# A change to a kernel

A Trainium2 kernel in raw Bass. Each change is traced through the code before it is run; then its result is given, and at the end why.

## The inputs

From the reference program:

~~~python
D_MODEL = 1024
BATCH = 1
SEQ = 512
DEPTH = 2
DEC_BATCH = 8
DEC_SEQ = 4
PAST_LEN = 2048
PAGE_SIZE = 128
NSA_HEADS = 8
NSA_KV_HEADS = 2
NSA_GROUP = NSA_HEADS // NSA_KV_HEADS
NSA_HD = 64
CMP_LEN = 32
CMP_STRIDE = 16
CMP_HIDDEN = 128
SEL_LEN = 64
N_SEL = 8
WINDOW = 512
Q_BLOCK = 128
ROPE_DIMS = NSA_HD // 4
ROPE_THETA = 500000.0
ML_HEADS = 4
ML_HD = 128
ML_W = ML_HEADS * ML_HD
ML_CHUNK = 64
CONV_W = 4
XA_HEADS = 4
XA_HD = 64
N_MEM = 256
D_FF = 4 * D_MODEL
EPS = 1e-6
NSA_Q_W = NSA_HEADS * NSA_HD
NSA_KV_W = 6 * NSA_KV_HEADS * NSA_HD
NSA_G_W = 3 * NSA_HEADS
COL_SPLITS = (NSA_Q_W, NSA_KV_W, NSA_G_W, 2 * ML_W, ML_W, ML_W, 2 * ML_HEADS)
IN_W = sum(COL_SPLITS)
MIX_W = NSA_Q_W + ML_W
kernel_name = 'nsa_mlstm_hymba_decode_step'
~~~

The reference program's inputs, by name, type and shape:

~~~text
x_prompt: float32 [1, 512, 1024]
x_sample: float32 [8, 4, 1024]
mem_prompt: float32 [1, 256, 1024]
cache_nsa_kv: float32 [160, 128, 2, 4, 2, 64]
cache_win_kv: float32 [2, 8, 512, 2, 2, 64]
cache_mem_kv: float32 [2, 8, 256, 2, 4, 64]
state_mlstm_C: float32 [2, 8, 4, 128, 128]
state_mlstm_n: float32 [2, 8, 4, 128]
state_mlstm_m: float32 [2, 8, 4]
state_conv: float32 [2, 8, 3, 1024]
page_table: int32 [8, 16]
norm_mix_g: float32 [2, 1024]
w_in: float32 [2, 1024, 3360]
nsa_qn_g: float32 [2, 64]
nsa_kn_g: float32 [2, 3, 64]
cmp_pos: float32 [2, 2, 32, 64]
cmp_w1: float32 [2, 2, 2048, 128]
cmp_w2: float32 [2, 2, 128, 64]
ml_conv_w: float32 [2, 4, 1024]
ml_conv_b: float32 [2, 1024]
ml_gate_b: float32 [2, 8]
ml_hn_g: float32 [2, 128]
w_out: float32 [2, 1024, 1024]
norm_xa_g: float32 [2, 1024]
norm_mem_g: float32 [2, 1024]
xa_wq: float32 [2, 1024, 256]
xa_wkv: float32 [2, 1024, 512]
xa_qn_g: float32 [2, 64]
xa_kn_g: float32 [2, 64]
xa_wo: float32 [2, 256, 1024]
norm_mlp_g: float32 [2, 1024]
mlp_w1: float32 [2, 1024, 4096]
mlp_w2: float32 [2, 4096, 1024]
~~~

## The kernel

This version passes the check below. Parts that the changes do not touch are left out, as marked.

~~~python
from contextlib import ExitStack
import numpy as np
import concourse.bass as bass
from concourse import mybir
F32 = mybir.dt.float32
I32 = mybir.dt.int32
ALU = mybir.AluOpType
ACT = mybir.ActivationFunctionType
AX = mybir.AxisListType
P = 128
D = 1024
KT = D // P
SEQ, DB, DS = 512, 8, 4
NS = DB * DS
TP = SEQ // P
TT = TP + 1
TOK = SEQ + NS
# ... lines 18 to 21 left out
HEADS, G, HG, HD = 8, 2, 4, 64
# ... lines 23 to 37 left out
ZQ, ZK, ZV, ZO, ZG, ZI = 0, 512, 1280, 1280 + MH * MV, 1792 + MH * MV, 1816 + MH * MV
# ... lines 39 to 58 left out
CH_AT = {}
# ... lines 60 to 70 left out
SLOT_AT = {1: 0, 0: 4224, 2: 8320, 3: 12416}
RING_W = 16512
POS_AT = 4096
LAST_AT = 4608
# ... lines 75 to 78 left out
SLOT, ORDER = dict(RING), [n for n, _ in RING]
FIRST_LOADS, SECOND_LOADS = ORDER[:ORDER.index("w1_1")], ORDER[ORDER.index("w1_1"):]
def slot_users():
    before, last = {}, {}
    for n in ORDER:
        before[n] = last.get(SLOT[n])
# ... lines 85 to 90 left out
class Stage:
    def __init__(self):
        self.parts = {}
# ... lines 94 to 99 left out
def build(nc, din, dout, staged):
    before = slot_users()
    with ExitStack() as ctx:
# ... lines 103 to 130 left out
        ps = ctx.enter_context(nc.psum_tensor("ps", [P, 8, 512], F32))
# ... lines 132 to 136 left out
        ropf = arena[:, _o:_o + KT * TOK]
        qkf = arena[:, _o + KT * TOK:_o + 2 * KT * TOK]
# ... lines 139 to 142 left out
        ident = cs("id")
# ... lines 144 to 168 left out
        def slot(n):
            at = LAST_AT if n == f"u{DB - 1}" else SLOT_AT[SLOT[n]]
# ... lines 171 to 178 left out
        class Chain:
            def __init__(self, done):
                self.done, self.count = done, 0
            def __call__(self, eng):
                def link(ins):
                    self.count += 1
                    ins.then_inc(self.done, 1)
                    eng.wait_ge(self.done, self.count)
# ... lines 187 to 249 left out
        def fill_ring(sp, l, loads):
            for n in loads:
# ... lines 252 to 268 left out
                if n in CH_AT:
                    at, w = CH_AT[n]
# ... lines 271 to 294 left out
        def load_ahead(sp, l, n, arrives):
            w, at = CH_AT[n][1], {"in4": 0, "qk0": CH_AT["in4"][1]}[n]
# ... lines 297 to 341 left out
        def projection_stage(stage, units, needs, norm, padding, after):
# ... lines 343 to 345 left out
            nth, cnt, steps = [], {"a": 0, "d": 0}, []
# ... lines 347 to 406 left out
        class TileNorm:
            def __init__(self, name, order, banks, gain_ready=None):
                self.squares, self.root, self.rows_ok, self.turned, self.out_a, self.out_d = [sem(f"{name}_{n}") for n in
                    ("squares", "root", "rows_ready", "turned", "copied_a", "copied_d")]
                self.order, self.gain_ready = order, gain_ready
                self.half = [ps[:, b, :].rearrange("p (k t) -> p k t", k=4) for b in banks]
# ... lines 413 to 437 left out
            def copy_a(self, act, n):
                t = self.order[n]
                act.wait_ge(self.turned, 2 * n + 1)
                nc.scalar.copy(hT[:, 0:4, t * P:t * P + P], self.half[0]).then_inc(self.out_a, 1)
# ... lines 442 to 468 left out
        def head_squares(link, v, c, tiles, scratch):
# ... lines 470 to 472 left out
            at = c + h * tiles.start
# ... lines 474 to 650 left out
        class Compression:
            PARTS = 6
            def __init__(self):
                self.prod, self.even_out, self.sums_ok, self.odd_ok, self.even_ok, self.hid_ok = [sem(f"compress_{n}") for n in
                    ("products", "even_copied", "pairs_added", "odd_ready", "even_ready", "hidden_ready")]
                self.pr2, self.ev2, self.weights_ok = [sem(f"compress_{n}") for n in ("outputs", "evicted", "weights_added")]
                self.xhid_ok, self.xpr2, self.xev2 = [sem(f"pcmp_{n}") for n in ("hidden_ready", "outputs", "evicted")]
                self.w1 = slot("cmpw").rearrange("p (k h j n) -> p k h j n", k=2, h=2, j=8)
                self.wsum = ring[:, WSUM_AT:WSUM_AT + 2048].rearrange("p (k j n) -> p k j n", k=2, j=8)
                self.w2 = pr("w2").rearrange("p (k d) -> p k d", k=2)
                self.hid = hTf[:, 3584:3584 + 8 * NC_S].rearrange("p (k b g c) -> p k b g c", k=2, b=2, g=G)
                self.xhid = hTf[:, 4896:4896 + 4 * NC_P].rearrange("p (k g c) -> p k g c", k=2, g=G)
                self.even, self.odd = hTf[:, 4608:4896], ropf[:, 3784:4072]
                self.part = 0
                read_at.update({f"u{u}": (self.prod, 3 * u + 3) for u in range(DB)})
                read_at["cmpw"] = read_at["cst"] = (self.prod, 3 * DB)
            def span(self, u):
                at, main, n = {0: (0, 0, 33), 1: (POS_AT, 8, 33), 6: (0, 0, 36), 7: (LAST_AT, 0, 36)}.get(
                    u, (SLOT_AT[1 - u % 2], 0, 32))
                return at, main, n
            def pages(self, u, j, odd, main=False):
                at, skip, n = self.span(u)
                if main and u < 2:
                    at, n = at + 16 * skip, 32
# ... lines 675 to 736 left out
            def take_even(self, act, u):
# ... lines 738 to 741 left out
                nc.scalar.copy(self.even[:, 0:n], ps[:, 5, 0:n]).then_inc(self.even_out, 1)
# ... lines 743 to 761 left out
            def add_pairs(self, dve, u):
                at, skip, n = self.span(u)
                if u < 2:
                    at, n = at + 16 * skip, 32
# ... lines 766 to 770 left out
            def take_odd(self, dve, link, u):
# ... lines 772 to 779 left out
                if u < 2:
                    dve.wait_ge(self.odd_ok, u + 1)
                    at = (256, 1)[u]
# ... lines 783 to 814 left out
        def mlstm_gates(l):
# ... lines 816 to 862 left out
            def scan_rows(dve, link):
# ... lines 864 to 882 left out
                nc.vector.tensor_tensor(n4(av), m3.to_broadcast([MH, DB, DS]), s4(grow), ALU.subtract).then_inc(ex, 1)
# ... lines 884 to 900 left out
        def prompt_mlstm(l, comp):
            gb, s_ok, kt, num, c_ok, w_ok, e_ok, p_ok, kw_ok, h_ok, cc_ok = [sem(f"mlp_{n}") for n in
# ... lines 903 to 905 left out
            def Pb(h, st, a, b):
                o = 1280 * (h % 2) + PB_AT[st] - P * st
                return hTf[:, o + a:o + b]
# ... lines 909 to 964 left out
            def _(act):
                link = act_chain(act)
                def exponent(h, st):
                    act.wait_ge(w_ok, 5 * h + st + 1)
                    w = W(TP * h + st)[:, st * P:SEQ]
                    nc.scalar.activation(w, w, ACT.Exp, scale=-1.0).then_inc(e_ok, 1)
                def state_weights(h):
                    act.wait_ge(w_ok, 5 * h + 5)
                    nc.scalar.activation(wpcol[:, h, :], wpcol[:, h, :], ACT.Exp).then_inc(e_ok, 1)
# ... lines 974 to 1001 left out
            def _(dve):
# ... lines 1003 to 1009 left out
                def probabilities(h, st):
                    u = TP * h + st
                    dve.wait_ge(e_ok, 5 * h + st + 1)
# ... lines 1013 to 1029 left out
                for h in range(MH):
# ... lines 1031 to 1035 left out
                    dve.wait_ge(e_ok, 5 * h + 5)
# ... lines 1037 to 1071 left out
        def sample_mlstm(l, comp):
# ... lines 1073 to 1077 left out
            kw, pT, tmp, decB, qm = (ropf[0:NS, 2592:2720], ropf[0:NS, 2720:2752], ropf[0:NS, 2752:2881],
# ... lines 1079 to 1086 left out
            def _(pe):
                pe.wait_ge(n_ld, 16)
                v = z[0:NS, TP, :]
                for h in range(MH):
# ... lines 1091 to 1097 left out
                    nc.tensor.transpose(ps[0:NS, 1, 128:256], qkT[:, MH + h, SEQ:TOK], ident).then_inc(gb, 1)
# ... lines 1099 to 1146 left out
            def _(dve):
                link = dve_chain(dve)
                dve.wait_ge(n_ld, 16)
                for h in range(MH):
# ... lines 1151 to 1159 left out
                    nc.vector.tensor_tensor(
                        vm, z[0:NS, TP, ZV + MV * h:ZV + MV * h + MD].rearrange("p (o d) -> p o d", o=1)
                        .to_broadcast([NS, DB, MD]),
                        oh.rearrange("p (b o) -> p b o", o=1).to_broadcast([NS, DB, MD]), ALU.mult).then_inc(dv, 1)
                    dve.wait_ge(ia, h + 1)
                    link(nc.vector.tensor_scalar(tmp, inter, ascol[:, h:h + 1], None, ALU.mult))
                    nc.vector.tensor_tensor(tmp, chunk, tmp, ALU.add).then_inc(taken, 1)
# ... lines 1167 to 1209 left out
        def prep_stage(l):
            tp, ea, ed = sem("prep_turned"), sem("prep_copied_a"), sem("prep_copied_d")
            heads_of = lambda t: ps[:, 3 * (t % 2), :]
# ... lines 1213 to 1237 left out
            def _(act):
                link = act_chain(act)
                act.wait_ge(cst_st[0], 32)
                for t in range(TT):
# ... lines 1242 to 1247 left out
                    nc.scalar.copy(o, i).then_inc(ea, 1)
# ... lines 1249 to 1259 left out
        def tile_attention(stage, l, units, outs, between):
            s_ok, mx, e_ok, scaled, pt, ptc, o_ok, o_used = [sem(f"{stage}_{n}") for n in
                ("scores", "maxima", "exponentials", "probs_scaled", "probs_turned", "probs_copied", "outputs", "outputs_read")]
            Pb = lambda u: hTf[:, 512 * (u % 6):512 * (u % 6) + 512]
            PT = lambda u: hTf[:, 3072 + 512 * (u % 4):3584 + 512 * (u % 4)]
            st = lambda u, c: stat[:, 8 * (u % 8) + c:8 * (u % 8) + c + 1]
            N = len(units)
            block = new_stage()
            @block.tensor
            def _(pe):
                def scores(u):
                    q, k, n = units[u][0:3]
                    if u >= 3:
                        pe.wait_ge(e_ok, u - 2)
                    nc.tensor.matmul(ps[:, u % 3, 0:n], q, k, start=True, stop=True).then_inc(s_ok, 1)
                def turn(u):
                    n = units[u][2]
                    pe.wait_ge(scaled, u + 1)
# ... lines 1278 to 1281 left out
                    ins.then_inc(pt, 1)
                def values(u):
                    pe.wait_ge(ptc, u + 2)
                    pair = u // 2
                    if pair >= 2:
                        pe.wait_ge(o_used, pair - 1)
# ... lines 1288 to 1303 left out
            def _(act):
                def copied(u):
                    act.wait_ge(pt, u + 1)
# ... lines 1307 to 1309 left out
                    nc.scalar.copy(PT(u)[:, 0:n], ps[:, 3 + u % 2, 0:n]).then_inc(ptc, 1)
                for u in range(N + 8):
                    if u < N:
                        n = units[u][2]
                        act.wait_ge(mx, u + 1)
                        if u >= 6:
                            act.wait_ge(pt, u - 5)
                        nc.scalar.activation(Pb(u)[:, 0:n], ps[:, u % 3, 0:n], ACT.Exp, bias=st(u, 0),
                                             accum_out=st(u, 1)).then_inc(e_ok, 1)
# ... lines 1319 to 1322 left out
            def _(dve):
                link = dve_chain(dve)
                def scale(u):
                    n = units[u][2]
                    dve.wait_ge(e_ok, u + 1)
                    link(nc.vector.reciprocal(st(u, 2), st(u, 1)))
                    p = Pb(u)[:, 0:n]
                    nc.vector.tensor_scalar(p, p, st(u, 2), None, ALU.mult).then_inc(scaled, 1)
                def output(pair):
                    dve.wait_ge(o_ok, pair + 1)
                    nc.vector.tensor_copy(outs[pair], ps[:, 5 + pair % 2, 0:P]).then_inc(o_used, 1)
# ... lines 1334 to 1343 left out
        def prompt_attention(l, comp):
            s_ok, shifted, r_ok, e_ok, pt, ptc, o_ok, o_used = [sem(f"pc_{n}") for n in
# ... lines 1346 to 1349 left out
            zg = z[:, :, ZG:ZG + 24].rearrange("p t (h r) -> p t h r", r=3)
# ... lines 1351 to 1353 left out
            def _(pe):
                def scores(t):
                    if t:
                        pe.wait_ge(shifted, t)
                    for h in range(HEADS):
                        g, hg = h % G, h // G
# ... lines 1360 to 1363 left out
                def turn(t):
# ... lines 1365 to 1369 left out
                    ins.then_inc(pt, 1)
                def values(t):
                    pe.wait_ge(ptc, 2 * t + 2)
                    if t:
                        pe.wait_ge(o_used, t)
                    for h in range(HEADS):
                        g, hg = h % G, h // G
# ... lines 1377 to 1401 left out
            def _(act):
                def exponential(t):
                    act.wait_ge(shifted, t + 1)
                    nc.scalar.activation(E(t), E(t), ACT.Exp).then_inc(e_ok, 1)
                def copies(t):
                    act.wait_ge(pt, t + 1)
                    if t >= 2:
                        act.wait_ge(o_ok, t - 1)
                    for i in range(2):
                        nc.scalar.copy(eT(t)[:, 4 * i:4 * i + 4, :],
                                       ps[0:n, 1 + i, :].rearrange("p (h t) -> p h t", h=4)).then_inc(ptc, 1)
                def output(t):
                    act.wait_ge(o_ok, t + 1)
                    nc.scalar.copy(z[:, t, ZQ:ZQ + 512], ps[:, 3, :]).then_inc(o_used, 1)
# ... lines 1416 to 1434 left out
            def _(dve):
                link = dve_chain(dve)
                bc = lambda a: a.rearrange("p (h o) -> p h o", o=1).to_broadcast([P, HEADS, n])
                def shift(t):
                    e, top_ = E(t), stat[:, 32 * (t % 2):32 * (t % 2) + 8]
                    dve.wait_ge(s_ok, t + 1)
                    if t >= 2:
                        dve.wait_ge(pt, t - 1)
                    ma = cs("cma")[:, n * t:n * t + n].rearrange("p (o c) -> p o c", o=1).to_broadcast([P, HG, n])
                    for g in range(G):
                        src = scores_of(g).rearrange("p (h c) -> p h c", h=HG)
                        link(nc.vector.tensor_tensor(e[:, g:HEADS:G, :], src, ma, ALU.add))
                    link(nc.vector.tensor_reduce(top_, e, AX.X, ALU.max))
                    nc.vector.tensor_tensor(e, e, bc(top_), ALU.subtract).then_inc(shifted, 1)
                def gated_rows(t):
                    e, st = E(t), lambda i: stat[:, 32 * (t % 2) + 8 * i:32 * (t % 2) + 8 * i + 8]
                    mm = cs("cmm")[:, n * t:n * t + n].rearrange("p (o c) -> p o c", o=1).to_broadcast([P, HEADS, n])
                    dve.wait_ge(e_ok, t + 1)
# ... lines 1453 to 1455 left out
                    link(nc.vector.reciprocal(st(2), st(1)))
                    link(nc.vector.tensor_tensor(st(3), st(2), zg[:, t, :, 0], ALU.mult))
                    nc.vector.tensor_tensor(e, e, bc(st(3)), ALU.mult).then_inc(r_ok, 1)
                def head_rows(first, last):
                    for t, h in [(t, h) for t in range(TT) for h in range(MH)][first:last]:
# ... lines 1461 to 1469 left out
                comp.finish_even(dve, DB - 2)
                comp.take_prompt_keys(dve)
                shift(0)
                comp.add_pairs(dve, DB - 1)
                shift(1)
                gated_rows(0)
                comp.take_odd(dve, link, DB - 1)
                comp.evict(dve, DB - 2)
                gated_rows(1)
                shift(2)
                comp.finish_even(dve, DB - 1)
                gated_rows(2)
                shift(3)
                comp.take_prompt_values(dve)
                gated_rows(3)
                comp.evict(dve, DB - 1)
        s_sel, s_win, s_cmp = qkf[:, 0:PAST + NS], qkf[:, 2080:2080 + WIN + NS], qkf[:, 2624:2752]
        imp, rep, top, impc = qkf[:, 2752:2785], qkf[:, 2786:2819], qkf[:, 2820:2828], qkf[:, 2828:2956]
        oT = qkf[:, 3000:3384].rearrange("p (r h t) -> p r h t", r=3, h=HG)
        qblk = qkf[:, 3400:3656].rearrange("p (b r) -> p b r", b=DB)
        pT = hTf[:, 0:23 * P].rearrange("p (i r) -> p i r", i=23)
        class Samples:
# ... lines 1492 to 1498 stand in the diff
                self.use, self.reader, count = {}, [], {"a": 0, "d": 0}
                def add(name, reader):
                    self.use[name] = len(self.reader)
                    count[reader] += 1
                    self.reader.append((reader, count[reader]))
                for p in range(steps):
                    for hb in range(2):
# ... lines 1506 to 1513 stand in the diff
                    read_at[f"win{hb}"] = (self.wr, self.use[hb, 5] + 1)
                self.keyT = [gain[:, P * i:P * i + P] for i in range(7)]
                self.keyT += [z[:, i // 4, ZV + P * (i % 4):ZV + P * (i % 4) + P] for i in range(16)]
                self.orow = qkf[:, 3656:3656 + 3 * P]
                self.rows = [slice(32 * b4, 32 * b4 + 32) for b4 in range(4)]
            def bank(self, hb, k):
                return ps[:, 6 + self.use[hb, k] % 2, :]
            def st(self, hb, c, w=1):
                return stat[:, 40 + 20 * hb + c:40 + 20 * hb + c + w]
            def was_read(self, eng, hb, k):
                r, n = self.reader[self.use[hb, k]]
                eng.wait_ge(self.rd[r], n)
            def bank_free(self, pe, hb, k):
                if self.use[hb, k] >= 2:
                    r, n = self.reader[self.use[hb, k] - 2]
                    pe.wait_ge(self.rd[r], n)
            def written(self, eng, hb, k):
                eng.wait_ge(self.wr, self.use[hb, k] + 1)
            def new_scores(self, pe, hb):
                pe.wait_ge(self.q_ok, 1)
                self.bank_free(pe, hb, 0)
                o = self.bank(hb, 0)
# ... lines 1536 to 1541 left out
                ins.then_inc(self.wr, 1)
            def window_scores(self, pe, hb):
                arrived(pe, f"win{hb}")
                self.bank_free(pe, hb, 1)
# ... lines 1546 to 1548 left out
                ins.then_inc(self.wr, 1)
            def importance(self, pe, hb):
                pe.wait_ge(self.pc_ok, hb + 1)
                self.bank_free(pe, hb, 2)
                nc.tensor.matmul(self.bank(hb, 2)[:, 0:NC_S], cs("grp"), s_cmp[:, 0:NC_S], start=True,
                                 stop=True).then_inc(self.wr, 1)
            def turn(self, pe, hb, k, tiles):
                self.bank_free(pe, hb, k)
                pe.wait_ge(self.ex, 3 * hb + (2 if k < 10 else 3))
                for i, (src, n) in enumerate(tiles):
                    ins = nc.tensor.transpose(self.bank(hb, k)[0:n, P * i:P * i + P], src, ident)
                ins.then_inc(self.wr, 1)
# ... lines 1561 to 1567 left out
            def cmp_window_values(self, pe, hb):
                self.bank_free(pe, hb, 5)
                self.was_read(pe, hb, 3)
                self.was_read(pe, hb, 4)
# ... lines 1572 to 1584 left out
                ins.then_inc(self.wr, 1)
            def key_scores(self, pe, hb, c):
# ... lines 1587 to 1589 left out
                self.bank_free(pe, hb, 6 + c)
# ... lines 1591 to 1594 left out
                ins.then_inc(self.wr, 1)
            def selected_values(self, pe, hb):
                self.bank_free(pe, hb, 15)
                for k in (12, 13, 14):
                    self.was_read(pe, hb, k)
# ... lines 1600 to 1611 left out
                ins.then_inc(self.wr, 1)
            def turn_outputs(self, pe, hb):
# ... lines 1614 to 1617 left out
                ins.then_inc(self.wr, 1)
# ... lines 1619 to 1622 left out
            def copy_cmp_window(self, act, link, hb):
                self.written(act, hb, 3)
                link(nc.scalar.copy(self.keyT[0][0:NC_S, :], self.bank(hb, 3)[0:NC_S, 0:P]))
                nc.scalar.copy(gain[:, P:4 * P], self.bank(hb, 3)[:, P:4 * P]).then_inc(self.rd["a"], 1)
            def copy_window_end(self, dve, link, hb):
                self.written(dve, hb, 4)
                link(nc.vector.tensor_copy(self.keyT[4], self.bank(hb, 4)[:, 0:P]))
                nc.vector.tensor_copy(self.keyT[5][0:NS, :], self.bank(hb, 4)[0:NS, P:2 * P]).then_inc(self.rd["d"], 1)
            def copy_selected(self, eng, hb, i):
                self.written(eng, hb, 10 + i)
                src = self.bank(hb, 10 + i)
                if i == 4:
                    nc.vector.tensor_copy(self.keyT[6][0:NS, :], src[0:NS, 0:P]).then_inc(self.rd["d"], 1)
                elif i % 2 == 0:
                    nc.scalar.copy(z[:, i, ZV:ZV + 512], src).then_inc(self.rd["a"], 1)
                else:
                    nc.vector.tensor_copy(z[:, i, ZV:ZV + 512], src).then_inc(self.rd["d"], 1)
            def queries(self, dve, link):
                link(nc.vector.memset(qblk, 0.0))
                for g in range(G):
                    for hg in range(HG):
                        p = slice(64 * g, 64 * g + 64)
                        c = 16 * g + 4 * hg
                        link(nc.vector.tensor_copy(qblk[p, :, c:c + 4],
                                                   qT[p, hg, SEQ:TOK].rearrange("p (b t) -> p b t", b=DB)))
                nc.vector.memset(impc[:, 127:128], 0.0).then_inc(self.q_ok, 1)
            def take_new_scores(self, dve, link, hb):
                src, new = self.bank(hb, 0), cs("new")[:, 32 * hb:32 * hb + 32]
                self.written(dve, hb, 0)
# ... lines 1652 to 1654 left out
                nc.vector.tensor_tensor(s_sel[:, PAST:], src[:, 160:192], new, ALU.add).then_inc(self.rd["d"], 1)
            def cmp_probabilities(self, dve, link, hb):
                dve.wait_ge(self.ex, 3 * hb + 1)
                link(nc.vector.reciprocal(self.st(hb, 2), self.st(hb, 1)))
                nc.vector.tensor_scalar(s_cmp[:, 0:NC_S], s_cmp[:, 0:NC_S], self.st(hb, 2), None,
                                        ALU.mult).then_inc(self.pc_ok, 1)
            def take_window_scores(self, dve, link, hb):
                src = self.bank(hb, 1)
                self.written(dve, hb, 1)
                link(nc.vector.tensor_copy(s_win[:, 4:WIN], src[:, 4:WIN]))
                nc.vector.tensor_tensor(s_win[:, 0:4], src[:, 0:4], cs("low"), ALU.add).then_inc(self.rd["d"], 1)
                self.was_read(dve, hb, 1)
                nc.vector.tensor_reduce(self.st(hb, 4), s_win, AX.X, ALU.max, negate=True).then_inc(self.mx, 1)
            def select_blocks(self, dve, link, hb):
                self.written(dve, hb, 2)
                nc.vector.tensor_copy(impc[:, 0:NC_S], self.bank(hb, 2)[:, 0:NC_S]).then_inc(self.rd["d"], 1)
                self.was_read(dve, hb, 2)
# ... lines 1672 to 1680 left out
            def take_cmp_window_outputs(self, dve, link, hb):
                self.written(dve, hb, 5)
                dve.wait_ge(self.ex, 3 * hb + 2)
                link(nc.vector.reciprocal(self.st(hb, 6), self.st(hb, 5)))
                link(nc.vector.tensor_copy(self.orow[:, 0:P], self.bank(hb, 5)[:, 0:P]))
                nc.vector.tensor_scalar(self.orow[:, P:2 * P], self.bank(hb, 5)[:, P:2 * P], self.st(hb, 6), None,
                                        ALU.mult).then_inc(self.rd["d"], 1)
            def take_key_scores(self, dve, link, hb, c):
                self.written(dve, hb, 6 + c)
                quarter = s_sel[:, c * 512:c * 512 + 512]
                per_block = rep[:, 8 * c:8 * c + 8].rearrange("p (s i) -> p s i", i=1).to_broadcast([P, 8, SELB])
                nc.vector.tensor_tensor(quarter.rearrange("p (s i) -> p s i", s=8),
                                        self.bank(hb, 6 + c).rearrange("p (s i) -> p s i", s=8), per_block,
                                        ALU.add).then_inc(self.rd["d"], 1)
                self.was_read(dve, hb, 6 + c)
# ... lines 1696 to 1699 left out
            def take_selected_outputs(self, dve, link, hb):
                self.written(dve, hb, 15)
                dve.wait_ge(self.ex, 3 * hb + 3)
                link(nc.vector.reciprocal(self.st(hb, 10), self.st(hb, 9)))
                nc.vector.tensor_scalar(self.orow[:, 2 * P:3 * P], self.bank(hb, 15)[:, 0:P], self.st(hb, 10), None,
                                        ALU.mult).then_inc(self.rd["d"], 1)
            def take_turned_outputs(self, dve, link, hb):
                self.written(dve, hb, 16)
                for r, at in enumerate((0, 256, 128)):
                    for g in range(G):
                        p = slice(64 * g, 64 * g + 64)
                        src = self.bank(hb, 16)[p, at:at + P].rearrange("p (b g h t) -> p g h b t", b=4, g=G, h=HG)[:, g]
                        ins = nc.vector.tensor_copy(
                            oT[p, r, :, 16 * hb:16 * hb + 16].rearrange("p h (b t) -> p h b t", b=4), src)
                        ins.then_inc(self.rd["d"], 1) if (r, g) == (2, G - 1) else link(ins)
        def attention(l):
            s_ok, mx, e_ok, f_ok, pt, ptc, v_ok, o_used = [sem(f"att_{n}") for n in
                ("scores", "maxima", "exponentials", "factors", "probs_turned", "probs_copied", "values", "outputs_read")]
            N = TP * HG * 2
            n_of = lambda p: (TP - p // (2 * HG)) * P
            heads_of = lambda p: (TP - 1 - p // (2 * HG), p // 2 % HG, p % 2)
            halves = lambda p: 1 if n_of(p) <= 256 else 2
            turns = lambda p: sum(halves(i) for i in range(p))
            S = lambda p: ps[:, 2 * (p % 2):2 * (p % 2) + 2, :]
            PTB, OB = ps[:, 4, :], ps[:, 5, :]
            Pb = lambda p, g: hTf[:, 1024 * (p % 3) + 512 * g:1024 * (p % 3) + 512 * g + n_of(p)]
            PT = lambda p: hTf[:, 3072 + 1024 * (p % 2):3072 + 1024 * (p % 2) + 2 * n_of(p)]
# ... lines 1727 to 1738 stand in the diff
                def scores(p):
                    t, hg, r = heads_of(p)
                    kT = (kselT, kwinT)[r]
                    if p >= 2:
                        pe.wait_ge(e_ok, 2 * p - 2)
                    for g in range(G):
                        nc.tensor.matmul(S(p)[:, g, 0:n_of(p)], qT[64 * g:64 * g + 64, hg, t * P:t * P + P],
# ... lines 1746 to 1781 stand in the diff
                    if 2 <= p < N + 2:
                        turn(p - 2, 0)
                    for hb in range(2):
                        s, late = p - FIRST[hb], LATE[hb]
                        if s == 0:
                            samples.new_scores(pe, hb)
                        if s == 1:
                            samples.window_scores(pe, hb)
                        if s == 2:
                            samples.importance(pe, hb)
                        if s == 3:
                            samples.turn_cmp_window(pe, hb)
                        if s == 4:
                            samples.turn_window_end(pe, hb)
                        if s == 5:
                            samples.cmp_window_values(pe, hb)
                        for c in range(4):
                            if s == late + 6 + c // 2:
                                samples.key_scores(pe, hb, c)
                        for i in range(5):
                            if s == late + 9 + i // 2:
                                samples.turn_selected(pe, hb, i)
                        if s == late + 12:
                            samples.selected_values(pe, hb)
                        if s == late + 13:
# ... lines 1807 to 1814 stand in the diff
            def _(act):
                link = act_chain(act)
                def exponential(p, g):
                    act.wait_ge(mx, p + 1)
                    if p >= 3:
                        act.wait_ge(pt, turns(p - 2))
                    nc.scalar.activation(Pb(p, g), S(p)[:, g, 0:n_of(p)], ACT.Exp, bias=top(p, g),
                                         accum_out=total(p, g)).then_inc(e_ok, 1)
                def copied(p, part):
                    n = n_of(p)
                    if p >= 2:
                        act.wait_ge(v_ok, p - 1)
                    act.wait_ge(pt, turns(p) + part + 1)
                    if halves(p) == 1:
                        nc.scalar.copy(PT(p), PTB[:, 0:2 * n]).then_inc(ptc, 1)
                    else:
                        nc.scalar.copy(PT(p)[:, n * part:n * part + n], PTB[:, 0:n]).then_inc(ptc, 1)
                for p in range(STEPS):
                    if 2 <= p < N + 2:
                        copied(p - 2, 0)
                    if p < N:
                        exponential(p, 0)
                    if 2 <= p < N + 2 and halves(p - 2) == 2:
                        copied(p - 2, 1)
                    if p < N:
                        exponential(p, 1)
                    for hb in range(2):
                        s, late = p - FIRST[hb], LATE[hb]
                        if s == 0:
                            samples.exponentials(act, hb, 0)
                        if s == 1:
                            samples.exponentials(act, hb, 1)
                        if s == 3:
                            samples.copy_cmp_window(act, link, hb)
                        if s == late + 8:
                            samples.exponentials(act, hb, 2)
# ... lines 1851 to 1862 stand in the diff
            def _(dve):
                link = dve_chain(dve)
                def maxima(p):
                    n = n_of(p)
                    dve.wait_ge(s_ok, 2 * p + 2)
# ... lines 1868 to 1899 stand in the diff
                            samples.take_new_scores(dve, link, hb)
                        if s == 1:
                            samples.cmp_probabilities(dve, link, hb)
                            samples.take_window_scores(dve, link, hb)
                        if s == 2:
                            samples.select_blocks(dve, link, hb)
                        if s == 4:
                            samples.copy_window_end(dve, link, hb)
                        if s == 5:
                            samples.take_cmp_window_outputs(dve, link, hb)
                        for c in range(4):
                            if s == late + 6 + c // 2:
                                samples.take_key_scores(dve, link, hb, c)
                        for i in (1, 3, 4):
                            if s == late + 9 + i // 2:
                                samples.copy_selected(dve, hb, i)
                        if s == late + 12:
                            samples.take_selected_outputs(dve, link, hb)
                        if s == late + 13:
                            samples.take_turned_outputs(dve, link, hb)
        A = lambda a, n: arena[:, a:a + n]
        memx = A(TT * ZW, 2048).rearrange("p (t w) -> p t w", t=MT)
        zm = A(512, 1024).rearrange("p (t w) -> p t w", t=MT)
        kmT = A(ZW + 512, 512).rearrange("p (e m) -> p e m", e=2)
        memT = [A((2 + t) * ZW + 512, D).rearrange("p (k m) -> p k m", k=KT) for t in range(MT)]
        msq = qkf[:, 0:D]
# ... lines 1926 to 1937 left out
        def head_factors(link, view, g, c):
            t, h, w = view.shape[1], view.shape[2], view.shape[3]
            link(nc.vector.reciprocal(stat[:, 80 + c:80 + c + t * h], stat[:, 80 + c:80 + c + t * h]))
            r = stat[:, 80 + c:80 + c + t * h].rearrange("p (t h o) -> p t h o", t=t, o=1)
            link(nc.vector.tensor_tensor(view, view, r.to_broadcast([P, t, h, w]), ALU.mult))
            gg = g.rearrange("p (a b w) -> p a b w", a=1, b=1).to_broadcast([P, t, h, w])
# ... lines 1944 to 1946 left out
        def cross_attention(l):
# ... lines 1948 to 1954 left out
            def pe_between(pe, u):
                for hb in range(2):
# ... lines 1957 to 1968 left out
                    if s == 3:
                        pe.wait_ge(pn, hb + 1)
                        for i in range(2):
                            ins = nc.tensor.transpose(bank[:, i * P:i * P + P], sx[:, i * P:i * P + P], ident)
# ... lines 1973 to 2030 left out
        def mlp_hidden(l, arena_stored, norm):
# ... lines 2032 to 2053 left out
            def bank(s, m):
                return ps[:, (7 * s + IN_ORDER.index(m)) % 8, 0:W2]
# ... lines 2056 to 2083 left out
            def _(act):
                arena_stored(act)
                link = act_chain(act)
                def copy_first(s):
                    act.wait_ge(m_ok[1], s + 1)
                    nc.scalar.copy(C(s, 1, 1), bank(s, 1)).then_inc(c1, 1)
                def copy_fifth(s):
                    act.wait_ge(m_ok[5], s + 1)
                    nc.scalar.copy(C(s, 2, 2), bank(s, 5)).then_inc(c5, 1)
# ... lines 2093 to 2157 left out
        def mlp_out(l, used):
# ... lines 2159 to 2236 left out
            def _(act):
# ... lines 2238 to 2241 left out
                for h in range(2):
# ... lines 2243 to 2247 left out
                    nc.scalar.copy(U, both(1)).then_inc(freed[1], 1)
# ... lines 2249 to 2252 left out
                    nc.scalar.copy(V5, both(5)).then_inc(freed[5], 1)
# ... lines 2254 to 2262 left out
            def _(dve):
# ... lines 2264 to 2279 left out
                def add_half(h):
# ... lines 2281 to 2285 left out
                    samples = sum_groups(x[0:NS, TP, 512 * h:512 * h + 512], 512, onto=True)
                    if h:
                        dve.wait_ge(smp, 2)
                        samples(link, nc.vector, ps[:, 7, :]).then_inc(tiles_out, 1)
# ... lines 2290 to 2320 left out
                    samples(link, nc.vector, ps[:, 7, :]).then_inc(smp_out, 1)
# ... lines 2322 to 2373 left out
        def output_projection(l, norm, used):
# ... lines 2375 to 2471 left out
            def _(act):
# ... lines 2473 to 2487 left out
                for t in range(MT):
                    act.wait_ge(tp, t + 1)
                    nc.scalar.copy(memT[t][:, 0:4, :], turned(t, 0)).then_inc(ea, 1)
                load_gain(act, l, 1)
                for t in range(MT):
                    act.wait_ge(kv, t + 1)
                    nc.scalar.copy(zm[:, t, :], ps[:, 6 + t, :]).then_inc(kv_ok, 1)
# ... lines 2495 to 2509 left out
            def _(dve):
# ... lines 2511 to 2518 left out
                zg = z[0:NS, TP, ZG:ZG + 24].rearrange("p (h r) -> p h r", r=3)
                out = z[0:NS, TP, ZQ:ZQ + 512].rearrange("p (h d) -> p h d", h=HEADS)
                tmp = qkf[0:NS, 1024:1536].rearrange("p (h d) -> p h d", h=HEADS)
                for r in range(3):
# ... lines 2523 to 2525 left out
                    nc.vector.tensor_tensor(tmp if r else out, src, gt, ALU.mult).then_inc(own_done, 1)
# ... lines 2527 to 2529 left out
                nc.vector.tensor_tensor(out, out, tmp, ALU.add).then_inc(own_done, 1)
# ... lines 2531 to 2557 left out
        def cross_queries(l, norm):
# ... lines 2559 to 2593 left out
            def _(act):
                def copy(i):
                    act.wait_ge(prod, i + 1)
                    act.wait_ge(ev, i)
                    nc.scalar.copy(zx[:, order[i], :], bank(i)).then_inc(ev, 1)
# ... lines 2599 to 2612 left out
            def _(dve):
# ... lines 2614 to 2618 left out
                def factors(i):
                    dve.wait_ge(root, i + 1)
                    head_factors(link, heads(order[i]), pr("xq"), 40 + XH * order[i]).then_inc(q_ok, 1)
# ... lines 2622 to 2735 left out
        _, first_norm = new_group()
        with nc.Fori(0, DEPTH) as l:
# ... lines 2738 to 2747 left out
            held, first = new_group()
# ... lines 2749 to 2907 left out
~~~

## The check

Each version is built for the chip and then run in the instruction-level simulator with its race detector on. The run must end, and the outputs must be finite and agree with the reference within bounds. A version can fail by a data race, a semaphore race, a deadlock, NaN or inf, wrong values, a read of memory that it has not written, or a refusal by the build. The simulator fills memory that was never written with NaN and refuses most reads of bytes that still belong to an earlier tile. The race detector takes semaphore waits and drains, with what follows from them, as order. Queue order serves between TensorE's matmuls and transposes, except in the row-tile case below; on another engine it does not order a compute instruction's write after an earlier compute instruction's read, whatever the distance. It also counts as data races, when nothing orders them, two engines on one PSUM bank and 32-partition quadrant, reads included; two matmuls from different row tiles of one tiling mode into one bank and quadrant; and two Pool instructions in which different Q7 cores both read or both write the same 16 partitions, the cores being counted from each operand's start partition. A wait on an engine's compute instruction covers its earlier compute instructions. Most reads of SBUF or PSUM bytes last written under another tensor's name are refused, padding included.

## Change 1, to the kernel above

~~~diff
--- before.py
+++ after.py
@@ -1492,7 +1492,7 @@
             USES = {0: (0,), 1: (1,), 2: (2,), 3: (3,), 4: (4,), 5: (5,)}
             LATE_USES = {6: (6, 7), 7: (8, 9), 9: (10, 11), 10: (12, 13), 11: (14,), 12: (15,), 13: (16,)}
             READ_BY_ACT = (3, 10, 12)
-            def __init__(self, steps, first, late, spread_at):
+            def __init__(self, steps, first, late):
                 self.q_ok, self.wr, self.pc_ok, self.mx, self.ex = [sem(f"samp_{n}") for n in
                     ("queries", "bank_written", "cmp_probs", "maxima", "exponentials")]
                 self.rd = {"a": sem("samp_bank_read_a"), "d": sem("samp_bank_read_d")}
@@ -1506,8 +1506,6 @@
                         s = p - first[hb]
                         for k in self.USES.get(s, ()) + self.LATE_USES.get(s - late[hb], ()):
                             add((hb, k), "a" if k in self.READ_BY_ACT else "d")
-                    if p in spread_at:
-                        add(("spread", spread_at[p]), "a")
                 for hb in range(2):
                     read_at.update({f"k{2 * hb + i}": (self.wr, self.use[hb, 9] + 1) for i in range(2)})
                     read_at.update({f"v{2 * hb + i}": (self.wr, self.use[hb, 15] + 1) for i in range(2)})
@@ -1727,12 +1725,12 @@
             top = lambda p, g, w=1: stat[:, 2 * (p % 2) + g:2 * (p % 2) + g + w]
             total = lambda p, g, w=1: stat[:, 8 + 2 * (p % 4) + g:8 + 2 * (p % 4) + g + w]
             factor = lambda p, g, w=1: stat[:, 16 + 2 * (p % 4) + g:16 + 2 * (p % 4) + g + w]
-            spread = lambda q: ropf[:, 3784 + 256 * (q % 2):4040 + 256 * (q % 2)]
-            tmp = qkf[:, 4040:4296]
+            scaled = lambda p, g: ropf[:, 3784 + 256 * (p % 2) + P * g:3784 + 256 * (p % 2) + P * g + P]
+            OQ = lambda q: OB[:, P * (q % 2):P * (q % 2) + P]
             zg = z[:, :, ZG:ZG + 24].rearrange("p t (h r) -> p t h r", r=3)
             causal2 = cs("causal").rearrange("p (o c) -> p o c", o=1).to_broadcast([P, 2, P])
             STEPS, FIRST, LATE = N + 4, (1, 18), (0, 2)
-            samples = Samples(STEPS, FIRST, LATE, {p: (p - 3) // 2 for p in range(3, N + 3, 2)})
+            samples = Samples(STEPS, FIRST, LATE)
             block = new_stage()
             @block.tensor
             def _(pe):
@@ -1746,36 +1744,27 @@
                                          kT[64 * g:64 * g + 64, 0:n_of(p)], start=True, stop=True).then_inc(s_ok, 1)
                 def turn(p, part):
                     n = n_of(p)
-                    pe.wait_ge(e_ok, 2 * p + 2)
+                    pe.wait_ge(f_ok, 2 * p + 2)
                     if p or part:
                         pe.wait_ge(ptc, turns(p) + part)
                     for g in range(G):
                         if halves(p) == 1 or g == part:
                             for i in range(n // P):
                                 at = (g * n if halves(p) == 1 else 0) + P * i
-                                ins = nc.tensor.transpose(PTB[:, at:at + P], Pb(p, g)[:, P * i:P * i + P], ident)
+                                ins = nc.tensor.matmul(PTB[:, at:at + P], Pb(p, g)[:, P * i:P * i + P], scaled(p, g), start=True, stop=True)
                     ins.then_inc(pt, 1)
                 def values(p):
                     t, hg, r = heads_of(p)
                     pe.wait_ge(ptc, turns(p + 1))
-                    if r == 0 and p:
-                        pe.wait_ge(o_used, p // 2)
+                    if r == 0 and p >= 4:
+                        pe.wait_ge(o_used, p // 2 - 1)
                     for i in range(t + 1):
                         for g in range(G):
                             vc = ZK + 256 * (r + 1) + 128 + 64 * g
-                            ins = nc.tensor.matmul(OB[64 * g:64 * g + 64, P * r:P * r + P], z[:, i, vc:vc + 64],
+                            ins = nc.tensor.matmul(OQ(p // 2)[64 * g:64 * g + 64, :], z[:, i, vc:vc + 64],
                                                    PT(p)[:, g * n_of(p) + P * i:g * n_of(p) + P * i + P],
-                                                   start=(i == 0), stop=(i == t))
+                                                   start=(i == 0 and r == 0), stop=(i == t and r == 1))
                     ins.then_inc(v_ok, 1)
-                def spread_factors(q):
-                    pe.wait_ge(f_ok, q + 1)
-                    samples.bank_free(pe, "spread", q)
-                    o = samples.bank("spread", q)
-                    for r in range(2):
-                        for g in range(G):
-                            ins = nc.tensor.matmul(o[64 * g:64 * g + 64, P * r:P * r + P],
-                                                   factor(2 * q + r, g).to_broadcast([P, 64]), ident, start=True, stop=True)
-                    ins.then_inc(samples.wr, 1)
                 for p in range(STEPS):
                     if p < N:
                         scores(p)
@@ -1807,8 +1796,6 @@
                             samples.turn_outputs(pe, hb)
                     if 2 <= p < N + 2 and halves(p - 2) == 2:
                         turn(p - 2, 1)
-                    if 3 <= p < N + 3 and p % 2:
-                        spread_factors((p - 3) // 2)
                     if 3 <= p < N + 3:
                         values(p - 3)
             @block.scalar
@@ -1851,12 +1838,6 @@
                         for i in (0, 2):
                             if s == late + 9 + i // 2:
                                 samples.copy_selected(act, hb, i)
-                    if 3 <= p < N + 3 and p % 2:
-                        q = (p - 3) // 2
-                        samples.written(act, "spread", q)
-                        if q >= 2:
-                            act.wait_ge(o_used, q - 1)
-                        nc.scalar.copy(spread(q), samples.bank("spread", q)[:, 0:256]).then_inc(samples.rd["a"], 1)
                     if p == FIRST[0] + 14:
                         load_window(act, l, "win1")
             @block.vector
@@ -1868,32 +1849,29 @@
                     d = S(p)[:, :, n - P:n]
                     link(nc.vector.tensor_tensor(d, d, causal2, ALU.add))
                     nc.vector.tensor_reduce(top(p, 0, 2), S(p)[:, :, 0:n], AX.X, ALU.max, negate=True).then_inc(mx, 1)
-                def factors(q):
-                    t, hg, _ = heads_of(2 * q)
-                    dve.wait_ge(e_ok, 4 * q + 4)
-                    f = factor(2 * q, 0, 4)
-                    link(nc.vector.reciprocal(f, total(2 * q, 0, 4)))
-                    f = f.rearrange("p (r g) -> p r g", r=2)
-                    gates = zg[:, t, G * hg:G * hg + G, 1:3].rearrange("p g r -> p r g")
-                    nc.vector.tensor_tensor(f, f, gates, ALU.mult).then_inc(f_ok, 1)
+                def factors(p):
+                    t, hg, r = heads_of(p)
+                    dve.wait_ge(e_ok, 2 * p + 2)
+                    if p >= 2:
+                        dve.wait_ge(pt, turns(p - 1))
+                    link(nc.vector.reciprocal(factor(p, 0, 2), total(p, 0, 2)))
+                    for g in range(G):
+                        nc.vector.tensor_scalar(scaled(p, g), ident, factor(p, g), zg[:, t, G * hg + g, 1 + r:2 + r],
+                                                ALU.mult, ALU.mult).then_inc(f_ok, 1)
                 def output(q):
                     t, hg, _ = heads_of(2 * q)
                     dve.wait_ge(v_ok, 2 * q + 2)
-                    samples.was_read(dve, "spread", q)
-                    nc.vector.tensor_tensor(tmp, OB[:, 0:256], spread(q), ALU.mult).then_inc(o_used, 1)
-                    dve.wait_ge(o_used, q + 1)
                     out = z[:, t, ZQ + P * hg:ZQ + P * hg + P]
-                    link(nc.vector.tensor_tensor(out, tmp[:, 0:P], out, ALU.add))
-                    link(nc.vector.tensor_tensor(out, tmp[:, P:2 * P], out, ALU.add))
+                    nc.vector.tensor_tensor(out, OQ(q), out, ALU.add).then_inc(o_used, 1)
                 for p in range(STEPS + 1):
                     if p < N:
                         maxima(p)
                     if p == 0:
                         samples.queries(dve, link)
+                    if 1 <= p < N + 1:
+                        factors(p - 1)
                     if p >= 5 and p % 2:
                         output((p - 5) // 2)
-                    if 2 <= p < N + 2 and p % 2 == 0:
-                        factors((p - 2) // 2)
                     for hb in range(2):
                         s, late = p - FIRST[hb], LATE[hb]
                         if s == 0:
~~~

### Trace

**Step 1. Hunks in order.**
- `Samples.__init__`: drops `spread_at` and the `("spread", q)` uses, so the bank 6/7 rotation and the `rd["a"]` counts change.
- Names in `attention`: `spread` and `tmp` go. `scaled(p, g)` takes the same 512 columns of `ropf` (3784 to 4295). `OQ(q)` is one 128-column half of `OB`, which is `ps[:, 5, :]`.
- `turn`: waits on `f_ok` instead of `e_ok`, and multiplies by `scaled(p, g)` instead of transposing into bank 4.
- `values`: both `r` accumulate into `OQ(p // 2)`. The guard changes from `o_used >= p // 2` when `p` is non-zero to `o_used >= p // 2 - 1` when `p >= 4`.
- `spread_factors`, its call and the ScalarE copy of the spread are removed.
- VectorE: `factors(p)` runs per step and builds two diagonals; `output(q)` becomes one add from `OQ(q)`.

**Step 2. Is the scaled transpose the right arithmetic?** A matmul gives `lhsT.T @ rhs`. With `Pb` tile [query, key] as lhsT and `ident * factor * gate` as rhs, out[key, query] = Pb[query, key] * f[query]. This is the transposed tile, scaled per query. The two scalars are [P, 1] columns: `factor(p, g)` from `stat`, and `zg[:, t, G * hg + g, 1 + r:2 + r]`, the same gate elements the old slice `1:3` took. Both are in SBUF and used as fp32; two pointer scalars must share a dtype, and nothing printed gives them different ones. The arithmetic agrees with the old one.

**Step 3. Are `scaled`, `factor` and `total` reused too early?** `scaled(p, g)` has two slots by `p % 2`. `factors(2)` waits `pt >= turns(1)`, which covers `turn(0)`, the reader of slot 0. `factors(17)` waits `turns(16)`, covering `turn(15)`. `factors(31)` waits `turns(30)`, covering `turn(29)`. `f_ok` gains two per `p`, and `turn(p)` waits for `2 * p + 2`, so both diagonals are written first.
`total` has four slots: `exponential(p)` waits `pt >= turns(p - 2)`, hence `turn(p - 3)`, hence `f_ok` for `p - 3`, later on VectorE than the reads of `total(p - 4)`. `factor(p)` overwrites `factor(p - 4)`; the same `pt` wait leads back through `f_ok`. All three hold.

**Step 4. Does the new order deadlock?** VectorE step p: `maxima(p)`, `factors(p - 1)`, `output`. `factors(p - 1)` needs `e_ok >= 2p`, given by ScalarE step p - 1, and `pt >= turns(p - 2)`, given by TensorE step p - 1. `turn(p - 2)` at TensorE step p needs `f_ok >= 2p - 2`, given by VectorE step p - 1. First trip: VectorE step 1 runs `factors(0)` with only `e_ok >= 2`; TensorE step 2 then turns 0. Last: `factors(31)` at step 32, `turn(31)` at TensorE step 33, `values(31)` at step 34, `output(15)` at VectorE step 35 of 0 to 36. Each main-loop edge points to an earlier step or an earlier place in the same step, so no cycle appears.

**Step 5. Does the shorter sample rotation still agree with its waits?** `use` is built in step order, then `hb`, then `USES` before `LATE_USES`, as the TensorE loop issues. `bank_free` refers to the use two before, by its own reader and count. ScalarE reads uses 3, 10 and 12 only, each with one `rd["a"]`. The removed `written(act, "spread", q)`, `was_read(dve, "spread", q)` and `bank_free(pe, "spread", q)` went with their producer. No orphaned wait is printed.

**Step 6. Does the two-`r` accumulation keep its bits?** For q the writes are `values(2q)` with `start=(i == 0 and r == 0)`, then `values(2q + 1)` without start. Between them TensorE writes bank 4, banks 0 and 1, and banks 6 and 7 for samples; the printed lines put nothing in bank 5. The two `g` groups occupy partitions 0–63 and 64–127, so one's start leaves the other's quadrants alone, as the Trainium skill's PSUM page says of zero regions. The next start in the other half of the bank clears only bits, after group q has ended; its data stay. The sums are right.

**Step 7. Is bank 5 shared by two engines without an order?** Both halves of `OB` lie in one bank: `OQ = lambda q: OB[:, P * (q % 2):...]` with `OB = ps[:, 5, :]`. The reader is `nc.vector.tensor_tensor(out, OQ(q), out, ALU.add).then_inc(o_used, 1)` over all 128 partitions, and the writers cover all 128 between the two `g`.
Trip q = 1: `values(2)` is at TensorE step 5. Its guard `r == 0 and p >= 4` is false, so no `o_used` wait is made. It waits only for `ptc >= turns(3)`. `output(0)` is at VectorE step 5, after `v_ok >= 2`, given by `values(1)` at TensorE step 4. Thus `values(2)`, next in line after `values(1)`, writes columns 128 to 255 of bank 5 while `output(0)` may be reading columns 0 to 127.

**Step 8. Can some other wait order them?** TensorE's VectorE waits before `values(2)`: `turn(3, *)` at step 5 needs `f_ok >= 8`, given by `factors(3)` at VectorE step 4, before `output(0)`. `scores(5)` needs `e_ok >= 8`, from `exponential(3)`, behind `mx` of VectorE step 3. `ptc` of `copied(2)` at ScalarE step 4 follows nothing later. The sample work for `hb = 0` is at s = 4, `turn_window_end`; its `bank_free` refers to use 2, read at VectorE step 3, and its `ex` wait is on ScalarE step 2. None lies after `output(0)`.
In the other direction, `output(0)` waits for `v_ok >= 2`, which says nothing of `values(2)`. The pair is unordered.

**Step 9. Is it only the first trip?** At q = 8, `values(16)` waits `o_used >= 7`, which covers outputs 0 to 6, while `output(7)` reads the other half at VectorE step 19, the same step number as `values(16)` on TensorE. At q = 15, `values(30)` waits for 14, leaving `output(14)` open. The halves separate the bytes, not the bank. The PSUM page says a collision goes by bank and quadrant, disjoint columns included. The old guard `p // 2` waited for `output(q - 1)` itself.

**Step 10. Weighing.** Arithmetic, buffer reuse, accumulation bits and progress hold on the printed lines. The fault is the `o_used` guard loosened by one, as though the halves of `OB` were separate banks: TensorE writes and VectorE reads bank 5 in the same quadrants with no order between them, from `values(2)` against `output(0)` on. No build rule is seen broken earlier. The forecast is that the race detector reports a PSUM bank conflict.

Verdict before the run: it fails with a data race (chance of passing: 4 in 100).

### Result

The version failed with a data race.

~~~text
PsumBankConflict: PSUM bank conflict (core 0): DVE READ(ps) and the earlier PE WRITE(ps) both use PSUM bank 5, partitions 0-31, and nothing orders them: the earlier instruction is PE instruction #1020 and engine DVE is only synchronized with PE instructions through #1005.
Prior Instruction I-2955 :  PE Matmult out=[dt.float32@ps_set+2688:[[4096, 64], [1, 128]]] in=[dt.float32@hT_set+3328:[[5120, 128], [1, 128]], dt.float32@arena_set+5576:[[20404, 128], [1, 64]]] start_tensor_calc=False stop_tensor_calc=False tile_size=(128, 64) tile_position=(0, 0) 
Current Instruction I-8427 : DVE TensorTensor wait:S[att_values]>=2 out=[dt.float32@arena_set+7020:[[20404, 128], [1, 128]]] in=[dt.float32@ps_set+2560:[[4096, 128], [1, 128]], dt.float32@arena_set+7020:[[20404, 128], [1, 128]]] op=AluOpType.add  update:S[att_outputs_read]++1
~~~

## Trying a fix

Step 7 found this: the PE write at `ps` 2688 with `hT` 3328 is `values(2)`, `i = 2`, `g = 0`; the DVE read at 2560 after `att_values` 2 is `output(0)`. Every bank has its user, so the guard must again wait for `output(q - 1)`.

~~~diff
--- before.py
+++ after.py
@@ -1757,6 +1757,6 @@
                     t, hg, r = heads_of(p)
                     pe.wait_ge(ptc, turns(p + 1))
-                    if r == 0 and p >= 4:
-                        pe.wait_ge(o_used, p // 2 - 1)
+                    if r == 0 and p:
+                        pe.wait_ge(o_used, p // 2)
                     for i in range(t + 1):
                         for g in range(G):
~~~

`values(2q)` now follows `output(q - 1)`, and `values(2q + 1)` follows it in the queue; `output(q)` waits for both. At step 2q + 3 `output(q - 1)` needs `values(2q - 1)` of step 2q + 2, and `factors(2q + 2)` before it needs only earlier steps, so no cycle appears. The remaining risk is a second fault hidden in the diagonal products or the shorter sample rotation; nothing printed points to one. Chance of passing: 88 in 100.

The patched version passed the check.

The pass confirms that `pe.wait_ge(o_used, p // 2)` closes the race without a deadlock; the patched version was not run on a chip. It cures the fault and gives up the overlap of `values(2q)` with `output(q - 1)`, so the two parts of `OQ` now buy none. The diagonals, the single accumulation and the dropped spread remain. No other printed place needs mending.

## Why change 1 failed

The deciding rule, stated by the check and by the Trainium skill's PSUM page, is that two engines conflict by bank and 32-partition quadrant, not by column. Before the change, `if r == 0 and p` with a wait for `p // 2` kept each new pair behind the previous pair's read.

A chip would be harmed if the accesses overlap: the PSUM page gives `PSUM_COLLISION`, status 1004 and wrong reads, even at disjoint columns (not run).

The trace in hindsight. The forecast was right, and Step 7 decided it, with Step 8 ruling out another order for the reported pair. The 128 columns that Step 1, and later steps after it, call a half of `OB` or of the bank are a quarter of its 512; nothing rests on it. Step 7's "next in line" holds among the `values` calls alone, since scores, turns and sample work of step 5 come between. The message names neither of the later pairs of Step 9. Step 8 takes it that `turn_window_end`, whose lines are left out, goes through `turn`; the message settles that nothing ordered the reported pair. Step 8 also does not list the wait of `turn(3, 1)` for `copied(3, 0)`, which does not follow `output(0)` either.

To carry over. When a change splits a PSUM buffer into halves and loosens the reuse wait by one, check whether the halves lie in different banks or quadrants; if not, an access to one half by one engine and an access to the other half by another engine still need an order between them, reads included.
